# A change to a kernel

A Trainium2 kernel in raw Bass. Each change is traced through the code before it is run; then its result is given, and at the end why.

## The inputs

From the reference program:

~~~python
D_MODEL = 2048
BATCH = 1
SEQ = 512
DEPTH = 1
HEAD_DIM = 128
ATTN_HEADS = 8
ATTN_KV_HEADS = 2
ATTN_WIDTH = ATTN_HEADS * HEAD_DIM
KV_WIDTH = ATTN_KV_HEADS * HEAD_DIM
DN_HEADS = 8
DN_KEY_DIM = 128
DN_VAL_DIM = 128
DN_KEY_WIDTH = DN_HEADS * DN_KEY_DIM
DN_VAL_WIDTH = DN_HEADS * DN_VAL_DIM
MIX_WIDTH = ATTN_WIDTH + DN_VAL_WIDTH
N_DIR = 2
DN_QKV_WIDTH = 2 * DN_KEY_WIDTH + DN_VAL_WIDTH
IN_WIDTH = ATTN_WIDTH + 2 * KV_WIDTH + DN_QKV_WIDTH + DN_VAL_WIDTH + 2 * N_DIR * DN_HEADS
SHORT_CONV = 3
FFN_CONV = 3
D_FF = 5632
GRID_W = 64
ROPE_THETA = 10000.0
Q_BLOCK = 128
DN_CHUNK = 64
NORM_EPS = 1e-6
N_MOD = 6
kernel_name = "hymba_axial_gqa_gated_deltanet_convffn_adaln"
_drawn_inputs = setup_inputs
def setup_inputs(seed: int = 0) -> dict:
    key = jax.random.key(seed)
    ks = jax.random.split(key, 17)
    f32 = jnp.float32
    nrm = lambda k_, shape, s: jax.random.normal(k_, shape, f32) * s
    x = jax.random.normal(ks[0], (BATCH, SEQ, D_MODEL), f32)
    c = jax.random.normal(ks[1], (BATCH, D_MODEL), f32)
    w_ada = nrm(ks[2], (DEPTH, D_MODEL, N_MOD * D_MODEL), D_MODEL ** -0.5)
    b_ada = nrm(ks[3], (DEPTH, N_MOD * D_MODEL), 0.02)
    w_in = nrm(ks[4], (DEPTH, D_MODEL, IN_WIDTH), D_MODEL ** -0.5)
    attn_q_norm = 1.0 + nrm(ks[5], (DEPTH, HEAD_DIM), 0.02)
    attn_k_norm = 1.0 + nrm(ks[6], (DEPTH, HEAD_DIM), 0.02)
    dn_conv_w = nrm(ks[7], (DEPTH, SHORT_CONV, DN_QKV_WIDTH), SHORT_CONV ** -0.5)
    dn_A_log = jnp.log(jax.random.uniform(ks[8], (DEPTH, N_DIR, DN_HEADS), f32, 1.0, 16.0))
    dt = jnp.exp(jax.random.uniform(ks[9], (DEPTH, N_DIR, DN_HEADS), f32,
                                    float(np.log(1e-3)), float(np.log(1e-1))))
    dn_dt_bias = dt + jnp.log(-jnp.expm1(-dt))
    dn_norm_w = 1.0 + nrm(ks[10], (DEPTH, DN_VAL_DIM), 0.02)
    w_out = nrm(ks[11], (DEPTH, MIX_WIDTH, D_MODEL), MIX_WIDTH ** -0.5)
    w_up = nrm(ks[12], (DEPTH, D_MODEL, 2 * D_FF), D_MODEL ** -0.5)
    w_ffn_conv = nrm(ks[13], (DEPTH, FFN_CONV, 2 * D_FF), FFN_CONV ** -0.5)
    b_ffn_conv = nrm(ks[14], (DEPTH, 2 * D_FF), 0.02)
    w_down = nrm(ks[15], (DEPTH, D_FF, D_MODEL), D_FF ** -0.5)
    final_norm = 1.0 + nrm(ks[16], (D_MODEL,), 0.02)
    return {"x": x, "c": c, "w_ada": w_ada, "b_ada": b_ada, "w_in": w_in,
            "attn_q_norm": attn_q_norm, "attn_k_norm": attn_k_norm, "dn_conv_w": dn_conv_w,
            "dn_A_log": dn_A_log, "dn_dt_bias": dn_dt_bias, "dn_norm_w": dn_norm_w,
            "w_out": w_out, "w_up": w_up, "w_ffn_conv": w_ffn_conv, "b_ffn_conv": b_ffn_conv,
            "w_down": w_down, "final_norm": final_norm}
def setup_inputs(seed=0):
    import zlib
    import numpy as np
    out = dict(_drawn_inputs(seed))
    spreads = {}
    factors = {'attn_q_norm': 8.0,
     'attn_k_norm': 8.0,
     'dn_norm_w': 7.012,
     'b_ffn_conv': 4.912,
     'final_norm': 2.906}
    for name, (base, spread) in spreads.items():
        noise = np.random.default_rng([zlib.crc32(name.encode()), seed]).standard_normal(out[name].shape)
        drawn = base * np.exp(spread * noise) if base else spread * noise
        out[name] = __import__('jax').numpy.asarray(drawn.astype(out[name].dtype))
    for name, factor in factors.items():
        out[name] = (out[name] * factor).astype(out[name].dtype)
    return out
~~~

## The kernel

This version passes the check below. Parts that the changes do not touch are left out, as marked.

~~~python
from contextlib import ExitStack
import concourse.bass as bass
from concourse import mybir
ALU = mybir.AluOpType
ACT = mybir.ActivationFunctionType
AX = mybir.AxisListType
F32 = mybir.dt.float32
F32R = mybir.dt.float32r
BF16 = mybir.dt.bfloat16
P = 128
S = 512
DM = 2048
KT = DM // P
NB = S // P
HEADS = 8
KV_HEADS = 2
DFF = 5632
FT = DFF // P
CHUNKS = 4
FC = FT // CHUNKS
EPS = 1e-6
LOG_EXP = "natural_log_exp_and_others"
BIG = 1e30
UK = 8
# ... lines 25 to 29 left out
C_ID, C_ONE, C_EPS, C_ROT = 0, 128, 256, 258
# ... lines 31 to 41 left out
V_CONV = 115
V_FCONV = V_CONV + 72
V_FB = V_FCONV + 264
V_N = V_FB + 88
# ... lines 46 to 55 left out
    for d, (upto, after) in enumerate(((p <= f, p > f), (p >= f, p < f))):
# ... lines 57 to 78 left out
        self.sem, self.per = sem, per
    def after(self, i, k=None):
        return self.sem, i * self.per + (self.per if k is None else k)
def build(nc, A, out):
    ctx = ExitStack()
    with ctx:
        def sb(name, shape, dt=F32, where=ctx):
            return where.enter_context(nc.sbuf_tensor(name, shape, dt))
        def sem(name):
            return ctx.enter_context(nc.semaphore(name))
        def signal(name, per=1):
            return Signal(sem(name), per)
        act_hi = sb("act_hi", [P, KT, S], F32R)
# ... lines 92 to 96 left out
        act_lo = sb("act_lo", [P, KT, S], F32R)
        raw = [sb(f"raw{i}", [P, UK, P]) for i in range(2)]
        w_hi = [sb(f"w_hi{i}", [P, UK, P], F32R) for i in range(2)]
        w_lo = [sb(f"w_lo{i}", [P, UK, P], F32R) for i in range(2)]
        cst = sb("cst_sb", [P, C_N])
        col = sb("col", [P, V_N])
# ... lines 103 to 165 left out
        mh_hi = sb("mh_hi", [P, FC, S], F32R, mlp)
        mh_lo = sb("mh_lo", [P, FC, S], F32R, mlp)
        rstd = sb("rstd", [P, S], F32, mlp)
        gp = sb("gp", [P, 2, S + 2], F32, mlp)
        sb("after_gp", [P, 120], F32, mlp)
        cv = sb("cv", [P, 2, S], F32, mlp)
        prod = sb("prod", [P, S], F32, mlp)
        hn2 = sb("hn2", [P, 2, S], F32, mlp)
        hT = sb("hT", [P, KT, S], F32, mlp)
        sqacc = sb("sqacc", [P, S], F32, mlp)
        sq = sb("sq", [P, S], F32, mlp)
# ... lines 177 to 183 left out
        mhf_hi = mh_hi[:].rearrange("p t n -> p (t n)")
        mhf_lo = mh_lo[:].rearrange("p t n -> p (t n)")
        pw = [ctx.enter_context(nc.psum_tensor(f"pw{i}", [P, S], F32)) for i in range(2)]
        pdt = ctx.enter_context(nc.psum_tensor("pd", [P, 6, S], F32))
        pd = [pdt[:, i, :] for i in range(6)]
# ... lines 189 to 194 left out
        first_bank = [pw[0][:], pw[1][:], pd[0], pd[1], pd[2], pd[3]]
        summed_rows = [k for k in range(KT) if k not in TURNED_ROWS]
        def first_steps(j, k):
            return len(summed_rows) * j + summed_rows.index(k) + 1
        def first_turns(j, k):
            return len(TURNED_ROWS) * j + TURNED_ROWS.index(k) + 1
# ... lines 201 to 211 left out
        ones = cst[:, C_ONE:C_ONE + P]
# ... lines 213 to 215 left out
        w_in, w_out, w_up, w_down = A["w_in"][0], A["w_out"][0], A["w_up"][0], A["w_down"][0]
        HEAD0 = 8
        OUT0 = HEAD0 + 10 * HEADS
        MLP0 = OUT0 + 2 * KT
        MLP_PER = 4 * FC + 2 * KT
        raw_in = [sem(f"raw_in{i}") for i in range(2)]
        hi_made = signal("hi_made")
        lo_made = signal("lo_made")
        unit_used = signal("unit_used")
        tile_taken = signal("tile_taken")
        out_taken = signal("out_taken")
        up_taken = signal("up_taken")
        consts_in, x_loaded, rows_in, c_in = sem("consts_in"), sem("x_loaded"), sem("rows_in"), sem("c_in")
# ... lines 229 to 235 stand in the diff
        first_sum, first_out = signal("first_sum"), signal("first_out")
        ada_step = signal("ada_step", KT)
        ada_sum = signal("ada_sum")
        ada_out = signal("ada_out")
        block = ctx.enter_context(nc.Block())
        conv_step = signal("conv_step", 9)
        gcur_made = signal("gcur_made")
        gu_made = signal("gu_made", 2)
# ... lines 244 to 313 left out
        sq_made, sq_added = signal("sq_made", KT), signal("sq_added", KT)
        ssum, rstd_step, scale2_made = signal("ssum"), signal("rstd_step", 2), signal("scale2_made")
        sqacc_step = signal("sqacc_step")
        h2_step, h2_hi, h2_lo = signal("h2_step", KT), signal("h2_hi", KT), signal("h2_lo", KT)
        sqacc_again = signal("sqacc_again")
        fconv_step = signal("fconv_step", 6)
        fsilu, fprod = signal("fsilu"), signal("fprod")
        mh_hi_made, mh_lo_made = signal("mh_hi_made"), signal("mh_lo_made")
# ... lines 322 to 324 left out
        TAPS = 3
        @block.sync
        def _(sp):
            sp.dma_start(cst[:, 0:C_FIRST], A["shape_constants"][:, 0:C_FIRST]).then_inc(consts_in, 16)
            sp.dma_start(rows[0:16, 5, :], A["c"].rearrange("o (n p) -> (o n) p", p=P)).then_inc(c_in, 16)
            for b in range(NB):
                sp.dma_start(x_in[:, b, :], A["x"][0, b * P:(b + 1) * P, :]).then_inc(x_loaded, 16)
            sp.dma_start(cst[:, C_FIRST:C_N], A["shape_constants"][:, C_FIRST:C_N]).then_inc(more_in, 16)
            sp.dma_start(wba, w_in[:, COL_BA:COL_BA + 32].rearrange("(k p) n -> p k n", p=P)).then_inc(ba_in, 16)
            def load(slot, u, src, n_k, first=False):
                if not first:
                    sp.wait_ge(lo_made.sem, u - 1)
                sp.dma_start(raw[slot][:, 0:n_k, :], src.rearrange("(k p) n -> p k n", p=P)).then_inc(raw_in[slot], 16)
            def tile(u, w, column, first=False):
                for j in range(2):
                    load(j, u + j, w[j * UK * P:(j + 1) * UK * P, bass.ds(column, P)], UK, first)
            def first_unit(u):
                rows_of = lambda k0, k1: w_in[k0 * P:k1 * P, :]
                if u >= 9 and u % 3 != 1:
                    k0 = 12 if u == 9 else 14
                    src, dst = rows_of(k0, k0 + 2)[:, COL_KA:COL_KA + 4 * P], raw[u % 2][:].rearrange("p (k t) n -> p k (t n)", t=4)
                elif u < 9 and u % 3 < 2:
                    c0 = (COL_KA, COL_VA)[u % 3]
                    src, dst = rows_of(4 * (u // 3), 4 * (u // 3) + 4)[:, c0:c0 + 2 * P], \
                        raw[u % 2][:].rearrange("p (k t) n -> p k (t n)", t=2)
                else:
                    src, dst = rows_of(4 * (u // 3), 4 * (u // 3) + 4), None
                if u >= 2:
                    sp.wait_ge(lo_made.sem, u - 1)
                if dst is not None:
                    sp.dma_start(dst, src.rearrange("(k p) n -> p k n", p=P)).then_inc(raw_in[u % 2], 16)
                    return
                by_tile = raw[u % 2][:].rearrange("p (k t) n -> p k t n", t=2)
                for t, (c0, landed) in enumerate(((COL_K, raw_in[u % 2]), (COL_Q, q_in))):
                    sp.dma_start(by_tile[:, :, t, :], src[:, c0:c0 + P].rearrange("(k p) n -> p k n", p=P)).then_inc(landed, 16)
            for u in range(12):
                first_unit(u)
            for t, c0 in ((2, COL_V), (3, COL_QA), (4, COL_Z)):
                tile(HEAD0 + 2 * t, w_in, c0)
            with sp.Fori(2, HEADS + 1) as after:
                for t, c0 in enumerate((COL_K, COL_Q, COL_V, COL_QA, COL_Z)):
                    tile(HEAD0 - 10 + 10 * after + 2 * t, w_in, after * P + (c0 - P))
            out_rows = w_out.rearrange("(k g p) n -> g p k n", g=2, p=P)
            for g in range(2):
                with sp.Fori(0, KT // 2) as i:
# ... lines 370 to 383 stand in the diff
            for b in range(NB):
                for i, scaled in enumerate((scaled_v, scaled_a)):
                    sp.wait_ge(scaled.sem, b + 1)
                    sp.dma_start(out[0, b * P:(b + 1) * P, i * half:(i + 1) * half], otok[:, b, i * half:(i + 1) * half]) \
                        .then_inc(stored, 16)
            sp.wait_ge(stored, 2 * 16 * NB)
        def at(t, i, width=S):
            return t[:, bass.ds(i * width, width)]
        @block.gpsimd
        def _(pool):
            for j, (k0, k1) in enumerate(PIECES):
                for k in range(KT):
                    slot, landed, _ = first_slot(j, k)
# ... lines 397 to 402 left out
                    pool.dma_start(slot.rearrange("p (s n) -> p s n", s=2), rows_k[:, :, k0 * P:k1 * P]).then_inc(landed, 16)
# ... lines 404 to 406 left out
            def ada_load(h, k, first=False):
                if not (first and k < 2):
                    pool.wait_ge(ada_step.sem, h * KT + k - 1)
                pool.dma_start(ada_w[k % 2][:], A["w_ada"][0, k * P:(k + 1) * P, bass.ds((4 + h) * ADA_W, ADA_W)]) \
                    .then_inc(ada_in[k % 2], 16)
            def head(h, first=False):
                loads = {0: (2,), 1: (3,), 2: (4,), 3: (5, 6), 4: (7, 8), 5: (9, 10), 6: (11, 12, 13, 14, 15)}
                ada_load(h, 0, first)
                ada_load(h, 1, first)
                for n in range(LEVELS):
# ... lines 417 to 423 left out
                    nc.gpsimd.tensor_tensor(LTm, CT, mask, ALU.mult).then_inc(lm_made.sem, 1)
# ... lines 425 to 436 left out
        def _(act):
# ... lines 438 to 450 left out
            def split(q, slot, ahead=True):
                act.wait_ge(raw_in[slot], 16 * (q + 1))
                if ahead:
                    act.wait_ge(unit_used.sem, 2 * q + slot - 1)
                nc.scalar.activation(w_hi[slot][:], raw[slot][:], ACT.Copy).then_inc(hi_made.sem, 1)
            def evacuate(h, t, first=False):
                act.wait_ge(unit_used.sem, HEAD0 + 10 * h + 2 * t + 2)
# ... lines 458 to 463 left out
                nc.scalar.activation(dst, pw[t % 2][:], ACT.Copy).then_inc(tile_taken.sem, 1)
            act.wait_ge(*c_sum.after(0))
            nc.scalar.activation(cond[:], pd[3][:, 0:KT], ACT.Silu).then_inc(cond_made.sem, 1)
            nc.scalar.preload_act_table_set(LOG_EXP)
            act.wait_ge(*gate_row_sum.after(0))
            nc.scalar.activation(gates[:, 0, :], pd[2][:, 0:16], ACT.Copy).then_inc(gates_made.sem, 1)
# ... lines 470 to 477 left out
            nc.scalar.activation(nrm[:, 1, :], nrm[:, 0, :], ACT.Ln, scale=1.0 / DM, bias=eps1).then_inc(x_rstd.sem, 1)
# ... lines 479 to 486 left out
            for m in range(KT):
                act.wait_ge(*xt_sum.after(0, m + 1))
                nc.scalar.activation(x_feat[:, m, :], pd[m % 4], ACT.Copy).then_inc(x_turned.sem, 1)
# ... lines 490 to 492 left out
            for j, (k0, k1) in enumerate(PIECES):
                act.wait_ge(*first_out.after(j))
                for m in range(k0, k1):
                    nc.scalar.activation(act_hi[:, m, :], x_feat[:, m, :], ACT.Identity, scale=mod[:, 16 + m:17 + m],
                                         bias=mod[:, m:m + 1]).then_inc(hn_hi.sem, 1)
                    if m >= 2:
                        act.wait_ge(*hn_lo.after(0, m - 1))
                    nc.scalar.activation(hn_tmp[m % 2], x_feat[:, m, :], ACT.Identity, scale=mod[:, 16 + m:17 + m],
                                         bias=mod[:, m:m + 1]).then_inc(hn_full.sem, 1)
# ... lines 502 to 556 left out
            def head(h, first=False, out=False):
# ... lines 558 to 573 left out
                nc.scalar.activation(sqa, at(mixedf, h), ACT.Square).then_inc(sq_done.sem, 1)
                nc.scalar.activation(at(mixedf, HEADS + h), at(mixedf, HEADS + h), ACT.Silu).then_inc(silu_done.sem, 1)
                for part in (0, 1, 2):
                    act.wait_ge(*conv_step.after(h, 3 * (part + 1)))
                    nc.scalar.activation(act3[:, part, :], act3[:, part, :], ACT.Silu).then_inc(silu_done.sem, 1)
                    if part < 2:
                        act.wait_ge(*silu_done.after(h, part + 2))
                        nc.scalar.activation(tmp[:, part, :], act3[:, part, :], ACT.Square).then_inc(sq_done.sem, 1)
# ... lines 582 to 587 left out
                for i, (bank, scale, eps) in enumerate(((3, 1.0, eps1), (5, float(P), eps128), (2, 1.0 / P, eps1))):
                    act.wait_ge(*ss_sum.after(h, i + 1))
                    nc.scalar.activation(rstds[i], pd[bank], ACT.Ln, scale=scale, bias=eps).then_inc(ln_done.sem, 1)
# ... lines 591 to 600 left out
                for i, (to, bank) in enumerate(((ktf, pd[2]), (vtf, pd[0]))):
                    act.wait_ge(*tr_sum.after(h, i + 1))
                    nc.scalar.activation(to, bank, ACT.Copy).then_inc(tok_done.sem, 1)
# ... lines 604 to 607 left out
                def turned(b):
                    act.wait_ge(*pt_sum.after(h, b + 1))
                    nc.scalar.activation(PT[:, :, b * P:(b + 1) * P], blocks(pd[0]), ACT.Copy).then_inc(pt_taken.sem, 1)
                def level(n):
# ... lines 612 to 617 left out
                    nc.scalar.activation(Zf, zb, ACT.Copy).then_inc(z_taken.sem, 1)
# ... lines 619 to 642 left out
                nc.scalar.activation(two(TT), pd23, ACT.Copy).then_inc(tt_taken.sem, 1)
                def new_value(c):
                    nc.scalar.activation(vh[:, 0, :], pd[0][:, c * P:(c + 1) * P], ACT.Copy).then_inc(vf_made.sem, 1)
# ... lines 646 to 648 left out
                nc.scalar.activation(two(WT[:]), pd23, ACT.Copy).then_inc(wt_taken.sem, 1)
# ... lines 650 to 660 left out
                nc.scalar.activation(tmp[:, 1, :], pd[2], ACT.Ln, scale=1.0 / P, bias=eps1).then_inc(onorm.sem, 1)
                act.wait_ge(*onorm.after(h, 2))
                nc.scalar.activation(tmp[:, 1, :], tmp[:, 1, :], ACT.Exp, scale=-0.5).then_inc(onorm.sem, 1)
            head(0, first=True)
            with act.Fori(1, HEADS - 1) as h:
# ... lines 666 to 671 left out
            for m in range(10, KT):
                split((OUT0 + m + 1) // 2, (m + 1) % 2)
                for t in range(3 * (m - 10), min(3 * (m - 9), KT)):
                    act.wait_ge(*x2_sum.after(0, t + 1))
                    nc.scalar.activation(hT[:, t, :], pd[t % 6], ACT.Copy).then_inc(x2_taken.sem, 1)
                take_sum(m)
            def square(m):
                act.wait_ge(out_taken.sem, m + 1)
# ... lines 680 to 689 stand in the diff
                act.wait_ge(*rstd_step.after(i, 1))
                nc.scalar.activation(rstd[:], rstd[:], ACT.Exp, scale=-0.5).then_inc(rstd_step.sem, 1)
            inverse_rms(0)
            act.wait_ge(out_taken.sem, KT)
            nc.scalar.activation(gp[:, :, 0:1], cst[:, C_ZERO:C_ZERO + 2].unsqueeze(2), ACT.Copy).then_inc(up_taken.sem, 1)
            nc.scalar.activation(gp[:, :, S + 1:S + 2], cst[:, C_ZERO:C_ZERO + 2].unsqueeze(2), ACT.Copy).then_inc(up_taken.sem, 1)
            for m in range(KT):
# ... lines 697 to 705 stand in the diff
                        act.wait_ge(unit_used.sem, 2 * pair + 2 * part + 2)
                        act.wait_ge(fconv_step.sem, 6 * n + 3 * part + 3)
                        nc.scalar.activation(gp[:, part, 1:S + 1], pw[part][:], ACT.Copy).then_inc(up_taken.sem, 1)
                    split(pair + 1, 0)
                    up(0)
                    split(pair + 1, 1)
                    act.wait_ge(fconv_step.sem, 6 * n + 9)
                    nc.scalar.activation(cv[:, 0, :], cv[:, 0, :], ACT.Silu).then_inc(fsilu.sem, 1)
                    split(pair + 2, 0)
                    up(1)
                    split(pair + 2, 1)
                    act.wait_ge(*fprod.after(n))
                    act.wait_ge(unit_used.sem, 2 * base)
                    nc.scalar.activation(at(mhf_hi, f), prod[:], ACT.Copy).then_inc(mh_hi_made.sem, 1)
                def down(m, j=None):
                    split(base + 2 * FC + m + 1, 0)
# ... lines 722 to 732 stand in the diff
                        for j in range(2):
                            down(2 * i + j, j)
                else:
                    with act.Fori(0, KT) as m:
                        down(m)
            def turned(m, j):
# ... lines 739 to 745 stand in the diff
                turned(KT - 2 + j, j)
            act.wait_ge(*ssum.after(1))
            nc.scalar.activation(nrm[:, 1, :], pd[0][:, 0:NB], ACT.Ln, scale=1.0 / DM, bias=eps1).then_inc(rstd_step.sem, 1)
            act.wait_ge(*rstd_step.after(1, 1))
            nc.scalar.activation(nrm[:, 2, :], nrm[:, 1, :], ACT.Exp, scale=-0.5).then_inc(rstd_step.sem, 1)
            act.wait_ge(*rstd_step.after(1))
            act.wait_ge(fin_taken.sem, KT)
            for b in range(NB):
# ... lines 754 to 756 left out
        def _(dve):
            V = nc.vector
            def low(q, slot):
                dve.wait_ge(hi_made.sem, 2 * q + slot + 1)
                V.tensor_tensor(w_lo[slot][:], raw[slot][:], w_hi[slot][:].bitcast(F32), ALU.subtract).then_inc(lo_made.sem, 1)
            def first_add(j, k):
                acc = first_accumulator(j)
                n = first_steps(j, k)
                w, landed, value = first_slot(j, k)
                dve.wait_ge(landed, value)
                if k == 0:
# ... lines 768 to 771 left out
                    V.tensor_scalar(acc, w, cond[:, k:k + 1], None, ALU.mult).then_inc(first_step.sem, 1)
                else:
                    dve.wait_ge(first_step.sem, n - 1)
                    V.scalar_tensor_tensor(acc, w, cond[:, k:k + 1], acc, ALU.mult, ALU.add).then_inc(first_step.sem, 1)
            def first_columns(j):
# ... lines 777 to 779 left out
                V.tensor_tensor(mod[:, k0:k1], pd[5][:, 0:n], col[:, V_BADA + k0:V_BADA + k1], ALU.add)
                V.scalar_tensor_tensor(mod[:, 16 + k0:16 + k1], pd[5][:, n:2 * n], 1.0, col[:, V_BADA + 16 + k0:V_BADA + 16 + k1],
                                       ALU.add, ALU.add).then_inc(first_out.sem, 1)
            def ada_one(h, k):
                w = ada_w[k % 2][:]
                dve.wait_ge(ada_in[k % 2], 16 * (8 * h + k // 2 + 1))
                if k == 0:
                    V.tensor_scalar(ada_acc[:], w, cond[:, k:k + 1], None, ALU.mult).then_inc(ada_step.sem, 1)
                else:
                    dve.wait_ge(ada_step.sem, KT * h + k)
                    V.scalar_tensor_tensor(ada_acc[:], w, cond[:, k:k + 1], ada_acc[:], ALU.mult, ALU.add).then_inc(ada_step.sem, 1)
            def ada_columns(h):
                dve.wait_ge(*ada_sum.after(h))
                V.tensor_tensor(at(mod, h + 4, 8), pd[5][:, 0:8], at(col, h + 4, 8), ALU.add).then_inc(ada_out.sem, 1)
            def normed(m):
                dve.wait_ge(*hn_hi.after(0, m + 1))
                dve.wait_ge(*hn_full.after(0, m + 1))
                V.tensor_tensor(act_lo[:, m, :], hn_tmp[m % 2], act_hi[:, m, :].bitcast(F32), ALU.subtract).then_inc(hn_lo.sem, 1)
            dve.wait_ge(*cond_made.after(0))
            lows = ({12: 0, 14: 1}, {6: 2, 10: 3, 14: 4}, {6: 5, 10: 6, 14: 7}, {8: 8, 12: 9, 14: 10}, {12: 11})
            for j, (k0, k1) in enumerate(PIECES):
                for k in summed_rows:
                    first_add(j, k)
                    if j == 0 and k == 6:
                        dve.wait_ge(*cols_sum.after(0))
                        V.tensor_copy(col[:, 0:443], pd[0][:, 0:443]).then_inc(cols_made.sem, 1)
                        V.tensor_copy(col[:, 443:V_N], pd[1][:, 0:V_N - 443]).then_inc(cols_made.sem, 1)
                    if k in lows[j]:
                        low(lows[j][k] // 2, lows[j][k] % 2)
                    if j == 1 and k == 13:
                        dve.wait_ge(*ba_split.after(0, 1))
                        V.tensor_tensor(wba_lo[:], wba, wba_hi[:].bitcast(F32), ALU.subtract).then_inc(ba_split.sem, 1)
# ... lines 812 to 830 left out
            V.scalar_tensor_tensor(flat(1), t_x, 0.0, log_x, ALU.max, ALU.add).then_inc(gate_v.sem, 1)
            dve.wait_ge(*gate_v.after(0, 3))
            V.scalar_tensor_tensor(four(flat(1)), four(flat(1)), -1.0, gates[:, 1, :].unsqueeze(1).broadcast_to([P, NB, 16]),
                                   ALU.mult, ALU.mult).then_inc(gate_v.sem, 1)
            V.scalar_tensor_tensor(t_b, t_b, 0.0, log_b, ALU.min, ALU.subtract).then_inc(gate_v.sem, 1)
# ... lines 836 to 839 left out
            def kv_rotated(g):
                dve.wait_ge(*kv_rot.after(g))
                V.tensor_tensor(rotsin, pd[1], sinT, ALU.mult).then_inc(kv_step.sem, 1)
                V.tensor_tensor(ka[:, g, :], ka[:, g, :], cosT, ALU.mult).then_inc(kv_step.sem, 1)
                dve.wait_ge(*kv_step.after(g, 3))
                V.tensor_tensor(ka[:, g, :], ka[:, g, :], rotsin, ALU.add).then_inc(kv_step.sem, 1)
# ... lines 846 to 869 left out
            def head(h, first=False, out=False):
# ... lines 871 to 941 left out
                def level(n):
                    dve.wait_ge(*a_sum.after(h, n))
                    for d in range(2):
                        part = alternate(Tf[d], 1 << n)[:, :, d]
# ... lines 946 to 983 left out
                V.tensor_tensor(EG[:], EG[:], both(act3[:, 1, :]), ALU.mult).then_inc(qd_made.sem, 1)
# ... lines 985 to 987 left out
                V.tensor_scalar(at(mixedf, h), pd[1], 1.0, None, ALU.mult).then_inc(av_taken.sem, 1)
                spread = ktok[:].unsqueeze(1).broadcast_to([P, 2, NB, P])
                dve.wait_ge(*tok_done.after(h, 1))
                V.tensor_tensor(kg, spread, factor(3), ALU.mult).then_inc(kg_made.sem, 1)
                V.tensor_tensor(kd, spread, factor(2), ALU.mult).then_inc(kd_made.sem, 1)
                s(7)
                ada_next(11)
                for c in range(NB):
# ... lines 996 to 1002 left out
                    for d in range(2):
                        if c < NB - 1:
# ... lines 1005 to 1008 left out
                            else:
                                dve.wait_ge(*state_made.after(h, 2 * (c - 1) + d + 1))
                                V.scalar_tensor_tensor(st[:, d, :], st[:, d, :], glast[:, d, cc:cc + 1], pd[2 + d][:, 0:P],
                                                       ALU.mult, ALU.add).then_inc(state_made.sem, 1)
# ... lines 1013 to 1016 left out
                V.scalar_tensor_tensor(act3[:, 1, :], pd[4], col[:, V_DNW:V_DNW + 1], tmp[:, 1, :],
                                       ALU.mult, ALU.mult).then_inc(mix_step.sem, 1)
                dve.wait_ge(*mix_step.after(h, 1))
                V.tensor_tensor(at(mixedf, HEADS + h), act3[:, 1, :], at(mixedf, HEADS + h), ALU.mult).then_inc(mix_step.sem, 1)
            head(0, first=True)
            with dve.Fori(1, HEADS - 1) as h:
# ... lines 1023 to 1027 left out
            V.tensor_scalar(mod[:, 64:80], mod[:, 64:80], 1.0, None, ALU.add).then_inc(scale2_made.sem, 1)
            dve.wait_ge(*mx_lo.after(0))
            V.memset(sqacc[:], 0.0).then_inc(sqacc_step.sem, 1)
            def residual(unit_end, m, bank, gate):
                dve.wait_ge(unit_used.sem, unit_end)
                V.scalar_tensor_tensor(at(hTf, m), bank, mod[:, bass.ds(gate + m, 1)], at(hTf, m), ALU.mult, ALU.add) \
                    .then_inc(out_taken.sem, 1)
            def add_square(m):
                dve.wait_ge(sq_made.sem, m + 1)
                dve.wait_ge(sqacc_step.sem, 1 + m)
                V.tensor_tensor(sqacc[:], sqacc[:], sq[:], ALU.add).then_inc(sqacc_step.sem, 1)
            def add_sum(t):
                dve.wait_ge(*x2_taken.after(0, t + 1))
                dve.wait_ge(sums_taken.sem, t + 1)
                V.scalar_tensor_tensor(hT[:, t, :], sums[t], mod[:, 32 + t:33 + t], hT[:, t, :], ALU.mult, ALU.add) \
                    .then_inc(sums_added.sem, 1)
            for m in range(10, KT):
                low((OUT0 + m + 1) // 2, (m + 1) % 2)
                for t in range(max(0, 3 * (m - 11)), 3 * (m - 10)):
                    if t < 12:
                        add_sum(t)
            low((OUT0 + KT) // 2, 1)
# ... lines 1050 to 1061 stand in the diff
                dve.wait_ge(*h2_hi.after(0, m + 1))
                V.scalar_tensor_tensor(act_lo[:, m, :], hn2[:, m % 2, :], mod[:, 48 + m:49 + m], act_hi[:, m, :].bitcast(F32),
                                       ALU.add, ALU.subtract).then_inc(h2_lo.sem, 1)
            for m in range(KT):
                if m >= 2:
                    dve.wait_ge(*h2_lo.after(0, m - 1))
                V.scalar_tensor_tensor(hn2[:, m % 2, :], hT[:, m, :], mod[:, 64 + m:65 + m], rstd[:], ALU.mult, ALU.mult) \
# ... lines 1069 to 1124 stand in the diff
            chunk(CHUNKS - 1, last=True)
            dve.wait_ge(*rstd_step.after(1))
            dve.wait_ge(fin_taken.sem, KT)
            for b in range(NB):
                left = otok[:, b, 0:DM // 2]
                V.tensor_scalar(left, left, nrm[:, 2, b:b + 1], None, ALU.mult).then_inc(scaled_v.sem, 1)
        @block.tensor
        def _(pe):
            M, TR = pe.matmul, pe.transpose
            def out_part(g, q, slot, ks):
                if ks[0] == 0:
                    pe.wait_ge(lo_made.sem, 2 * q + slot + 1)
                for k in ks:
                    t = OUT_TILES[g][k]
                    M(pw[slot][:], w_hi[slot][:, k, :], act_hi[:, t, :], start=k == 0, stop=False)
                    M(pw[slot][:], w_hi[slot][:, k, :], act_lo[:, t, :], start=False, stop=False)
                    ins = M(pw[slot][:], w_lo[slot][:, k, :], act_hi[:, t, :], start=False, stop=k == UK - 1)
                if ks[-1] == UK - 1:
                    ins.then_inc(unit_used.sem, 1)
            def part(q, slot, ks, bank, n_k=UK, k0=None, hi=act_hi, lo=act_lo, ready=None):
                k0 = slot * UK if k0 is None else k0
                ks = range(n_k) if ks is None else ks
                if ks[0] == 0:
                    pe.wait_ge(lo_made.sem, 2 * q + slot + 1)
                for k in ks:
                    if ready:
                        pe.wait_ge(*ready(k0 + k))
                    first, last = slot == 0 and k == 0, slot == 1 and k == n_k - 1
                    M(bank, w_hi[slot][:, k, :], hi[:, k0 + k, :], start=first, stop=False)
                    M(bank, w_hi[slot][:, k, :], lo[:, k0 + k, :], start=False, stop=False)
                    ins = M(bank, w_lo[slot][:, k, :], hi[:, k0 + k, :], start=False, stop=last)
                if ks[-1] == n_k - 1:
                    ins.then_inc(unit_used.sem, 1)
# ... lines 1158 to 1170 left out
            def whole(q, bank, n_k=(UK, UK), hi=act_hi, lo=act_lo, ready=None):
                part(q, 0, None, bank, n_k=n_k[0], k0=0, hi=hi, lo=lo, ready=ready)
                part(q, 1, None, bank, n_k=n_k[1], k0=n_k[0], hi=hi, lo=lo, ready=ready)
# ... lines 1174 to 1184 left out
            M(pd[2][:, 0:32], ones[0:1, :], arow, start=True, stop=True).then_inc(gate_row_sum.sem, 1)
# ... lines 1186 to 1196 left out
            def first_turned(j, k):
                w, landed, value = first_slot(j, k)
                pe.wait_ge(landed, value)
# ... lines 1200 to 1219 left out
            def first_unit(u, k0, k1, end=True):
                if k0 % 4 == 0 or u % 3 != 1:
                    pe.wait_ge(lo_made.sem, u + 1)
                s = u % 2
                tiles = (0, 1, 2, 3) if u in (9, 11) else ((0, 1), (2, 3), (4, 5))[u % 3 if u < 9 else 2]
                base = 4 * (u // 3) if u not in (9, 11) else k0
# ... lines 1226 to 1305 left out
            def head(h, g, first=False, out=False):
# ... lines 1307 to 1445 left out
                for c in range(NB):
                    at_block = (c, NB - 1 - c)
                    if c:
# ... lines 1449 to 1452 left out
                        for d, cc in enumerate(at_block):
                            M(blk(pd[4], cc), st[:, d, :], blk(EG[:, d, :], cc), start=False, stop=True, skip_group_check=True)
                    for d, cc in enumerate(at_block):
                        pe.wait_ge(*new_made[d].after(h, c + 1))
                        if c < NB - 1:
                            M(pd[2 + d][:, 0:P], kd[:, d, cc, :], vh[:, d, :], start=True, stop=True).then_inc(s_sum.sem, 1)
                    for d, cc in enumerate(at_block):
                        ins = M(blk(pd[4], cc), vh[:, d, :], DD[:, d, cc, :], start=c == 0 and d == 0, stop=True,
# ... lines 1461 to 1465 left out
                M(pd[2], ones, tmp[:, 0, :], start=True, stop=True).then_inc(sso_sum.sem, 1)
            head(0, 0, first=True)
            with pe.Fori(1, HEADS // 2) as h:
                head(h, 0)
            with pe.Fori(HEADS // 2, HEADS - 1) as h:
# ... lines 1471 to 1473 left out
            for m in range(10, KT):
                pe.wait_ge(sums_taken.sem, m - 1)
                out_part(0, (OUT0 + m) // 2, m % 2, range(UK))
# ... lines 1477 to 1482 left out
                    for b in range(NB):
                        ins = TR(pd[t % 6][:, b * P:(b + 1) * P], xs[:, t % X_SLOTS, b, :], ident)
                    ins.then_inc(x2_sum.sem, 1)
            pe.wait_ge(*mx_lo.after(0))
            for m in range(2):
                pe.wait_ge(sums_taken.sem, KT - 1 + m)
                out_part(1, (OUT0 + KT) // 2, m, range(UK))
            with pe.Fori(1, KT // 2) as i:
# ... lines 1491 to 1506 stand in the diff
                    pe.wait_ge(out_taken.sem, KT * (c + 1) + m - 1)
                    pe.wait_ge(mh_lo_made.sem, FC * c + 6)
# ... lines 1509 to 1515 stand in the diff
                    down(0, 0)
                    down(1, 1)
                with pe.Fori(1 if last else 0, KT // 2) as i:
                    for j in range(2):
                        down(2 * i + j, j)
                        if last:
                            turn_back(2 * i + j - 2, j)
            chunk(0, first=True)
            with pe.Fori(1, CHUNKS - 1) as c:
                chunk(c)
            chunk(CHUNKS - 1, last=True)
# ... lines 1527 to 1533 stand in the diff
_INS = ["x", "c", "w_ada", "b_ada", "w_in", "attn_q_norm", "attn_k_norm", "dn_conv_w", "dn_A_log", "dn_dt_bias",
        "dn_norm_w", "w_out", "w_up", "w_ffn_conv", "b_ffn_conv", "w_down", "final_norm"]
def kernel(**inputs):
    import numpy as np
    import concourse.bacc as bacc
    from concourse.bass_utils import run_bass_kernel_spmd
    nc = bacc.Bacc("TRN2", target_bir_lowering=False, num_devices=1)
# ... lines 1541 to 1551 left out
~~~

## The check

Each version is built for the chip and then run in the instruction-level simulator with its race detector on. The run must end, and the outputs must be finite and agree with the reference within bounds. A version can fail by a data race, a semaphore race, a deadlock, NaN or inf, wrong values, a read of memory that it has not written, or a refusal by the build. The simulator fills memory that was never written with NaN and refuses most reads of bytes that still belong to an earlier tile.

## Change 1, to the kernel above

~~~diff
--- before.py
+++ after.py
@@ -229,7 +229,7 @@
         x2_in, stored, ba_in, small_in = [sem(f"x2_in{i}") for i in range(X_SLOTS)], sem("stored"), sem("ba_in"), sem("small_in")
         lvl_in = [sem(f"lvl_in{i}") for i in range(2)]
         ada_in = [sem(f"ada_in{i}") for i in range(2)]
-        q_in = sem("q_in")
+        q_in, up_in = sem("q_in"), [sem(f"up_in{i}") for i in range(2)]
         summed_in = [sem(f"summed_in{i}") for i in range(len(summed_slots))]
         turned_in = [sem(f"turned_in{i}") for i in range(2)]
         first_step, first_gemv = signal("first_step"), signal("first_gemv")
@@ -370,14 +370,23 @@
                     for j in range(2):
                         sp.wait_ge(lo_made.sem, OUT0 + KT * g - 1 + 2 * i + j)
                         sp.dma_start(raw[j][:], out_rows[g][:, :, bass.ds((2 * i + j) * P, P)]).then_inc(raw_in[j], 16)
-            with sp.Fori(0, CHUNKS) as c:
-                with sp.Fori(0, FC) as f:
+            def chunk(c, first=0):
+                with sp.Fori(first, FC) as f:
                     for part in range(2):
                         tile(MLP0 + MLP_PER * c + 4 * f + 2 * part, w_up, part * DFF + (c * FC + f) * P)
                 with sp.Fori(0, KT) as m:
                     u = MLP0 + MLP_PER * c + 4 * FC + 2 * m
                     for j, (k0, n_k) in enumerate(((0, 6), (6, FC - 6))):
                         load(j, u + j, w_down[bass.ds((c * FC + k0) * P, n_k * P), bass.ds(m * P, P)], n_k)
+            for i in range(4):
+                sp.wait_ge(lo_made.sem, MLP0 + i - 1)
+                by_tile = raw[i % 2][:].rearrange("p (k t) n -> p k t n", t=2)
+                for t, landed in enumerate((raw_in[i % 2], up_in[i % 2])):
+                    rows_i = w_up[4 * i * P:4 * (i + 1) * P, t * DFF:t * DFF + P]
+                    sp.dma_start(by_tile[:, :, t, :], rows_i.rearrange("(k p) n -> p k n", p=P)).then_inc(landed, 16)
+            chunk(0, first=1)
+            with sp.Fori(1, CHUNKS) as c:
+                chunk(c)
             for j in range(2):
                 load(j, MLP0 + CHUNKS * MLP_PER + j, w_down[0:UK * P, 0:P], UK)
             half = DM // 2
@@ -680,10 +689,14 @@
                 act.wait_ge(sqacc_step.sem, 1 + m)
                 nc.scalar.activation(sq[:], at(hTf, m), ACT.Square).then_inc(sq_made.sem, 1)
             split((OUT0 + KT) // 2, 1)
-            with act.Fori(0, KT // 2) as i:
+            with act.Fori(0, KT // 2 - 1) as i:
                 for j in range(2):
                     split((OUT0 + KT) // 2 + i + 1, j)
                     square(2 * i + j)
+            for j in range(2):
+                act.wait_ge(up_in[j], 16)
+                split(MLP0 // 2, j)
+                square(KT - 2 + j)
             def inverse_rms(i):
                 act.wait_ge(*ssum.after(i))
                 nc.scalar.activation(rstd[:], pd[0], ACT.Ln, scale=1.0 / DM, bias=eps1).then_inc(rstd_step.sem, 1)
@@ -697,9 +710,23 @@
                 act.wait_ge(*h2_step.after(0, m + 1))
                 nc.scalar.activation(act_hi[:, m, :], hn2[:, m % 2, :], ACT.Identity, bias=mod[:, 48 + m:49 + m]) \
                     .then_inc(h2_hi.sem, 1)
-            def chunk(c, last=False):
+                if m in (6, 10):
+                    act.wait_ge(up_in[(6, 10).index(m)], 32)
+                    split(MLP0 // 2 + 1, (6, 10).index(m))
+            def first_up(part):
+                act.wait_ge(unit_used.sem, MLP0 + 4)
+                nc.scalar.activation(gp[:, part, 1:S + 1], pw[part][:], ACT.Copy).then_inc(up_taken.sem, 1)
+            split(MLP0 // 2 + 2, 0)
+            first_up(0)
+            first_up(1)
+            split(MLP0 // 2 + 2, 1)
+            act.wait_ge(fconv_step.sem, 9)
+            nc.scalar.activation(cv[:, 0, :], cv[:, 0, :], ACT.Silu).then_inc(fsilu.sem, 1)
+            act.wait_ge(*fprod.after(0))
+            nc.scalar.activation(mh_hi[:, 0, :], prod[:], ACT.Copy).then_inc(mh_hi_made.sem, 1)
+            def chunk(c, first=0, last=False):
                 base = MLP0 // 2 + MLP_PER // 2 * c
-                with act.Fori(0, FC) as f:
+                with act.Fori(first, FC) as f:
                     n = FC * c + f
                     pair = base + 2 * f
                     def up(part):
@@ -722,11 +749,12 @@
                     split(base + 2 * FC + m + 1, 1)
                     if last:
                         act.wait_ge(out_taken.sem, KT * CHUNKS + m + 1)
-                        act.wait_ge(sqacc_step.sem, KT + 1 + m)
+                        act.wait_ge(sqacc_step.sem, KT + m)
                         nc.scalar.activation(sq[:], at(hTf, m), ACT.Square).then_inc(sq_made.sem, 1)
                         if j is not None:
                             turned(m - 2, j)
                 if last:
+                    nc.scalar.preload_act_table_set(LOG_EXP)
                     down(0)
                     down(1)
                     with act.Fori(1, KT // 2) as i:
@@ -739,7 +767,8 @@
                 act.wait_ge(fin_sum.sem, m + 1)
                 nc.scalar.activation(otok[:, :, bass.ds(m * P, P)], pd[1 + j].rearrange("p (b n) -> p b n", n=P), ACT.Copy) \
                     .then_inc(fin_taken.sem, 1)
-            with act.Fori(0, CHUNKS - 1) as c:
+            chunk(0, first=1)
+            with act.Fori(1, CHUNKS - 1) as c:
                 chunk(c)
             chunk(CHUNKS - 1, last=True)
             for j in range(2):
@@ -1050,12 +1079,17 @@
             for t in range(12, KT):
                 add_sum(t)
             dve.wait_ge(*sums_added.after(0))
-            with dve.Fori(0, KT // 2) as i:
+            def out_tile(i, j, last=False):
+                m = 2 * i + j
+                low((OUT0 + KT) // 2 + i + 1, j)
+                residual(OUT0 + KT + m + 1, m, pw[j][:], 32)
+                if not last:
+                    add_square(m)
+            with dve.Fori(0, KT // 2 - 1) as i:
                 for j in range(2):
-                    m = 2 * i + j
-                    low((OUT0 + KT) // 2 + i + 1, j)
-                    residual(OUT0 + KT + m + 1, m, pw[j][:], 32)
-                    add_square(m)
+                    out_tile(i, j)
+            out_tile(KT // 2 - 1, 0)
+            out_tile(KT // 2 - 1, 1, last=True)
             dve.wait_ge(*rstd_step.after(0))
             dve.wait_ge(*scale2_made.after(0))
             def h2_low(m):
@@ -1069,56 +1103,66 @@
                     .then_inc(h2_step.sem, 1)
                 if m:
                     h2_low(m - 1)
+                if m in (8, 12):
+                    low(MLP0 // 2 + 1, (8, 12).index(m))
             h2_low(KT - 1)
             V.memset(cv[:, 0, 0:1], 0.0).then_inc(fconv_step.sem, 3)
             V.memset(cv[:, 1, 0:1], 0.0).then_inc(fconv_step.sem, 3)
-            def chunk(c, last=False):
+            def convolve(n, part):
+                w = [col[:, bass.ds(V_FCONV + 2 * FT * j + part * FT + n, 1)] for j in range(TAPS)]
+                bias = col[:, bass.ds(V_FB + part * FT + n, 1)]
+                dve.wait_ge(up_taken.sem, 2 * n + part + 3)
+                V.tensor_scalar(cv[:, part, :], gp[:, part, 0:S], w[0], bias, ALU.mult, ALU.add) \
+                    .then_inc(fconv_step.sem, 1)
+                for j in (1, 2):
+                    dve.wait_ge(fconv_step.sem, 6 * n + 6 + 3 * part + j)
+                    V.scalar_tensor_tensor(cv[:, part, :], gp[:, part, j:j + S], w[j], cv[:, part, :], ALU.mult, ALU.add) \
+                        .then_inc(fconv_step.sem, 1)
+            def gated(n, f):
+                dve.wait_ge(*fsilu.after(n))
+                dve.wait_ge(*fconv_step.after(n + 1))
+                V.tensor_tensor(prod[:], cv[:, 0, :], cv[:, 1, :], ALU.mult).then_inc(fprod.sem, 1)
+                dve.wait_ge(*mh_hi_made.after(n))
+                V.tensor_tensor(at(mhf_lo, f), prod[:], at(mhf_hi, f).bitcast(F32), ALU.subtract) \
+                    .then_inc(mh_lo_made.sem, 1)
+            low(MLP0 // 2 + 2, 0)
+            convolve(0, 0)
+            low(MLP0 // 2 + 2, 1)
+            convolve(0, 1)
+            gated(0, 0)
+            def chunk(c, first=0, last=False):
                 base = MLP0 // 2 + MLP_PER // 2 * c
-                with dve.Fori(0, FC) as f:
+                with dve.Fori(first, FC) as f:
                     n = FC * c + f
                     pair = base + 2 * f
-                    def convolve(part):
-                        w = [col[:, bass.ds(V_FCONV + 2 * FT * j + part * FT + n, 1)] for j in range(TAPS)]
-                        bias = col[:, bass.ds(V_FB + part * FT + n, 1)]
-                        dve.wait_ge(up_taken.sem, 2 * n + part + 3)
-                        V.tensor_scalar(cv[:, part, :], gp[:, part, 0:S], w[0], bias, ALU.mult, ALU.add) \
-                            .then_inc(fconv_step.sem, 1)
-                        for j in (1, 2):
-                            dve.wait_ge(fconv_step.sem, 6 * n + 6 + 3 * part + j)
-                            V.scalar_tensor_tensor(cv[:, part, :], gp[:, part, j:j + S], w[j], cv[:, part, :], ALU.mult, ALU.add) \
-                                .then_inc(fconv_step.sem, 1)
                     low(pair + 1, 0)
-                    convolve(0)
+                    convolve(n, 0)
                     low(pair + 1, 1)
                     low(pair + 2, 0)
-                    convolve(1)
+                    convolve(n, 1)
                     low(pair + 2, 1)
-                    dve.wait_ge(*fsilu.after(n))
-                    dve.wait_ge(*fconv_step.after(n + 1))
-                    V.tensor_tensor(prod[:], cv[:, 0, :], cv[:, 1, :], ALU.mult).then_inc(fprod.sem, 1)
-                    dve.wait_ge(*mh_hi_made.after(n))
-                    V.tensor_tensor(at(mhf_lo, f), prod[:], at(mhf_hi, f).bitcast(F32), ALU.subtract) \
-                        .then_inc(mh_lo_made.sem, 1)
+                    gated(n, f)
                 def down(m, j, reused=True):
                     low(base + 2 * FC + m + 1, 0)
                     low(base + 2 * FC + m + 1, 1)
                     residual(2 * base + 4 * FC + 2 * m + 2, m, pw[j][:], 80)
                     if last:
-                        dve.wait_ge(sq_made.sem, KT + m + 1)
-                        dve.wait_ge(sqacc_step.sem, KT + 1 + m)
-                        V.tensor_tensor(sqacc[:], sqacc[:], sq[:], ALU.add).then_inc(sqacc_step.sem, 1)
                         if reused:
                             dve.wait_ge(fin_sum.sem, m - 1)
                         dve.wait_ge(out_taken.sem, KT * CHUNKS + m + 1)
                         V.tensor_scalar(hn2[:, j, :], at(hTf, m), col[:, bass.ds(V_FN + m, 1)], None, ALU.mult) \
                             .then_inc(fin_made.sem, 1)
+                        dve.wait_ge(sq_made.sem, KT + m + 1)
+                        dve.wait_ge(sqacc_step.sem, KT + m)
+                        V.tensor_tensor(sqacc[:], sqacc[:], sq[:], ALU.add).then_inc(sqacc_step.sem, 1)
                 if last:
                     down(0, 0, reused=False)
                     down(1, 1, reused=False)
                 with dve.Fori(1 if last else 0, KT // 2) as i:
                     for j in range(2):
                         down(2 * i + j, j)
-            with dve.Fori(0, CHUNKS - 1) as c:
+            chunk(0, first=1)
+            with dve.Fori(1, CHUNKS - 1) as c:
                 chunk(c)
             V.memset(sqacc[:], 0.0).then_inc(sqacc_again.sem, 1)
             dve.wait_ge(*sqacc_again.after(0))
@@ -1491,16 +1535,32 @@
                 for j in range(2):
                     pe.wait_ge(out_taken.sem, 2 * i + j - 1)
                     out_part(1, (OUT0 + KT) // 2 + i, j, range(UK))
-            pe.wait_ge(sqacc_step.sem, KT + 1)
+            pe.wait_ge(sqacc_step.sem, KT)
             pe.wait_ge(*x2_taken.after(0))
-            M(pd[0], ones, sqacc[:], start=True, stop=True).then_inc(ssum.sem, 1)
+            M(pd[0], ones, sqacc[:], start=True, stop=False)
+            pe.wait_ge(sq_made.sem, KT)
+            M(pd[0], ones, sq[:], start=False, stop=True).then_inc(ssum.sem, 1)
+            def first_up():
+                pe.wait_ge(out_taken.sem, KT)
+                pe.wait_ge(up_taken.sem, 2)
+                for i in range(4):
+                    pe.wait_ge(lo_made.sem, MLP0 + i + 1)
+                    for k in range(4):
+                        m = 4 * i + k
+                        pe.wait_ge(*h2_lo.after(0, m + 1))
+                        for t in range(2):
+                            w = 2 * k + t
+                            M(pw[t][:], w_hi[i % 2][:, w, :], act_hi[:, m, :], start=m == 0, stop=False)
+                            M(pw[t][:], w_hi[i % 2][:, w, :], act_lo[:, m, :], start=False, stop=False)
+                            ins = M(pw[t][:], w_lo[i % 2][:, w, :], act_hi[:, m, :], start=False, stop=m == KT - 1)
+                    ins.then_inc(unit_used.sem, 1)
             def chunk(c, first=False, last=False):
                 base = MLP0 // 2 + MLP_PER // 2 * c
-                def up(f, ready=None):
+                def up(f):
                     for j in range(2):
                         pe.wait_ge(out_taken.sem, KT * (c + 1) - 1 + j)
                         pe.wait_ge(up_taken.sem, 2 * (FC * c + f) + j + 1)
-                        whole(base + 2 * f + j, pw[j][:], ready=ready if j == 0 else None)
+                        whole(base + 2 * f + j, pw[j][:])
                 def down(m, j):
                     q, bank = base + 2 * FC + m, pw[j][:]
                     pe.wait_ge(up_taken.sem, 2 * FC * (c + 1) + 1 + j)
@@ -1509,7 +1569,7 @@
                     part(q, 0, None, bank, n_k=6, k0=0, hi=mh_hi, lo=mh_lo)
                     part(q, 1, None, bank, n_k=FC - 6, k0=6, hi=mh_hi, lo=mh_lo, ready=lambda k: (mh_lo_made.sem, FC * c + k + 1))
                 if first:
-                    up(0, ready=lambda k: h2_lo.after(0, k + 1))
+                    first_up()
                 with pe.Fori(1 if first else 0, FC) as f:
                     up(f)
                 if last:
@@ -1527,7 +1587,7 @@
             for j in range(2):
                 pe.wait_ge(fin_taken.sem, KT - 3 + j)
                 turn_back(KT - 2 + j, j)
-            pe.wait_ge(sqacc_step.sem, 2 * KT + 1)
+            pe.wait_ge(sqacc_step.sem, 2 * KT)
             for b in range(NB):
                 ins = M(pd[0][:, b:b + 1], sqacc[:, b * P:(b + 1) * P], ones[:, 0:1], start=True, stop=True)
             ins.then_inc(ssum.sem, 1)
~~~

### Trace

1. Hunks in order.
- Semaphores: a pair `up_in` is added.
- SP: units 120 to 123 become mixed tiles (raw[0/1], `raw_in`, `up_in`); `chunk(0, first=1)` is peeled.
- ScalarE, out loop: 7 trips, then a tail that waits `up_in`. Splits of unit pair 61 move into the h2 loop at m=6 and 10. f=0 is peeled (gp, cv, mh_hi).
- ScalarE, last chunk: the wait becomes `KT + m`, and a table preload is added.
- VectorE: the last `add_square` is dropped; lows of pair 61 move to m=8 and 12; f=0 is peeled; the sqacc add moves after hn2.
- TensorE: ssum takes sqacc plus sq in pd[0]; `first_up` runs on pw[0] and pw[1]; the final count is 2*KT.

2. Constants: OUT0=8+80=88, MLP0=120, FC=11, MLP_PER=44+32=76, `(OUT0+KT)//2`=52.

3. Loads. For i=0, `sp.wait_ge(lo_made.sem, MLP0 + i - 1)` is 119, so unit 118, the last one in raw[0], has been lowered. i=1 waits 120, i=2 waits 121, i=3 waits 122. `by_tile[:, :, t, :]` takes four row tiles of part t, so slot index is 2k+t over 8 entries. Rows 4i*128 to 4(i+1)*128 and columns 0 and DFF cover both tiles in full after four units. Each unit adds 16 to raw_in and 16 to up_in. `chunk(0, first=1)` starts at unit 124 with wait 123, which continues the count.

4. Can one half of a slot be read before it lands? `split(60, j)` waits raw_in 16*61 and, just before, up_in[j] 16. `split(61, j)` waits raw_in 16*62 and up_in 32. DMAs complete in no queue order, but each half has its own semaphore. Unit 122's DMA needs lo_made 121, which follows hi_made 121 and so the first up_in wait. No mixture of increments can satisfy the 16.

5. Out tail. ScalarE's loop i=0..6 splits q=53..59; the tail splits 60 and squares m=14, 15. VectorE's i=0..6 plus two `out_tile(7, ·)` lower the same pairs. residual(14) waits unit_used 119, residual(15) waits 120. square(15) waits sqacc_step 16 = memset 1 + adds 0..14, and add 14 is still made. This agrees.

6. ssum. TensorE waits sqacc_step 16, so sqacc holds squares 0..14. It multiplies with stop=False, waits sq_made 16, and adds sq (square 15). All sixteen squares are counted once. Both operands are F32 in SBUF, and the output is one 512-column bank. Who overwrites sq next? ScalarE in the last chunk, after its own ssum wait in `inverse_rms(0)`. VectorE's later memset of sqacc follows rstd_step, which follows ssum.
VectorE no longer waits for sq_made 16; does its read of hT[15] follow residual(15)? The chain is out_taken 16, square(15), sq_made, ssum, rstd_step, VectorE's wait. It is closed.

7. h2 loop and a possible deadlock. At m=6 ScalarE needs unit_used 121, i.e. unit 120 on TensorE, which needs lo_made 121, h2_lo 1..4, out_taken 16 and up_taken 2. VectorE gives h2_lo 4 in its m=4 trip, with h2_hi 4 already made. At m=10 unit_used 122 needs h2_lo 8, from VectorE's m=8 trip, where `h2_low(7)` stands before `low(61,0)`. That low waits hi_made 123, made at ScalarE's m=6. `low(61,1)` at m=12 waits hi_made 124, made at m=10. h2_low(11) before it needs h2_hi 12, made at m=11, which ScalarE reaches. No cycle.

8. `first_up` on TensorE. m=4i+k runs 0..15, start at m=0 and stop at m=15 for each of two separate banks, so no cleared bits are shared. pw[0] and pw[1] are free by out_taken 16. w_lo[0] for unit 122 is rewritten after hi_made 123, and ScalarE had waited unit_used 121. The increments bring unit_used to 124.

9. ScalarE f=0. `split(62,0)` waits unit_used 123, reached with h2_lo 12 and lo_made 123. `first_up(0)` and `(1)` wait 124 and raise up_taken to 3 and 4; TensorE's up(1) waits exactly 3 and 4. The gp interior is disjoint from the zero columns, and n=0 has no earlier reader. Silu waits fconv_step 9 = 6 + 3. Product, mh_hi, mh_lo follow fsilu 1, fconv_step 12, fprod 1, mh_hi_made 1. The removed `unit_used 2*base` = 120 is implied by 124.

10. The removed wait `fconv_step.sem, 6 * n + 3 * part + 3` also tied the cv memset to up_taken. Is cv[:,0,0:1] now ordered? The memset and `V.tensor_scalar(cv[:, part, :]...)` are both VectorE writes, with `low(62,0)` between them. Neither hi_made 125 nor up_taken 3 depends on the memset. It is a same-engine write after write with no read between. The Trainium skill's VectorE page says the next op does not start until the pipe empties, and warns that this does not make a read-after-write safe. That warning is about a read, and here none occurs before the overwrite; the page also says that an unheld op starts earlier. The page does not settle write-after-write, so some risk stays. For part 1, `convolve(0,0)` waits fconv_step 7 and 8, beyond the memsets' 6.

11. Steady loop. At f=1, n=1: pair=62, splits and lows of 63 and 64, convolve waits up_taken 5 and 6, evacuation waits fconv_step 9 and 12. Pair 62 was split and lowered before. For f=10 the pair is 80, splits reach 82 = base+2*FC, as down(0) expects.

12. Last chunk. sqacc_step enters at 16. m=0 waits 16, m=1 waits 17, m=15 waits 31; the total is 32 = 2*KT. The memset is covered by `sqacc_again`. In the new order VectorE waits fin_sum m-1 before its add. turn_back(m-2) on TensorE needs fin_made from trip m-2. Its bank is freed by ScalarE's earlier turned calls; the exact wait in turn_back is left out. Square(m) waits only add m-1, so no circle through sq_made. hn2 still waits out_taken.

13. The preload sits after the last Silu; what follows is Copy, Square, Ln, Exp and Identity. LOG_EXP names the exp and ln set, and ScalarE's page puts copy in every set. The preload call itself is already used earlier.

14. Forecast: the counts, tile layouts and chains close. The riskiest new access is the TensorE read of sq, closed by `pe.wait_ge(sq_made.sem, KT)` and ScalarE's ssum wait. The residual doubt is the one-column overwrite of cv after its memset, a race only if the detector demands a semaphore between two in-order VectorE writes. A pass is the likelier result.

Verdict before the run: it passes the check (chance of passing: 76 in 100).

### Result

The version failed with a data race.

~~~text
RaceCondition: Single-core race (core 0)
WRITE(cv) without proper synchronization with prior op WRITE(cv) which is DVE instruction #1073, but this WRITE is only synchronized with DVE instructions through #1072.
Prior Instruction I-3856 : DVE Memset out=[dt.float32@cv_set:[[1024, 128], [1, 1]]] mode=Const constant=0  update:S[fconv_step]+=3
Current Instruction I-3861 : DVE TensorScalarPtr wait:S[up_taken]>=3 out=[dt.float32@cv_set:[[1024, 128], [1, 512]]] in=[dt.float32@gp_set:[[1028, 128], [1, 512]], dt.float32@col_set+187:[[539, 128], [1, 1]], dt.float32@col_set+451:[[539, 128], [1, 1]]] op0=AluOpType.mult reverse0=False op1=AluOpType.add reverse1=False apply_transpose=False is_tensor_scalar_addr=False is_scalar_tensor_tensor=False is_tensor_tensor_scan=False negate_second_output=False  update:S[fconv_step]++1
~~~

## Trying a fix

Step 10 of the trace found it: Memset I-3856 writes `cv[:, 0, 0:1]`, and TensorScalarPtr I-3861, the first tap of `convolve(0, 0)`, overwrites it after waiting only for `up_taken` 3. The peeled path needs VectorE to wait for the two memsets' `fconv_step` count, 6.

~~~diff
--- before.py
+++ after.py
@@ -1127,4 +1127,5 @@
                     .then_inc(mh_lo_made.sem, 1)
             low(MLP0 // 2 + 2, 0)
+            dve.wait_ge(fconv_step.sem, 6)
             convolve(0, 0)
             low(MLP0 // 2 + 2, 1)
~~~

The two memsets give exactly 3 + 3 = 6 before any tap adds, so the wait orders both columns before the first tap and cannot block. Later counts 7, 8, 9 and 12 stay as they are. The increments it does not count come after it in VectorE's order. The remaining risk is a second fault hidden so far, in the moved splits, the split `ssum` or the last chunk's new `sqacc_step` counts, whose chains appear closed. Chance of passing: 84 in 100.

The patched version passed the check.

The passing run confirms the new wait and shows no second fault; the patched version was not run on a chip. The patch cures the fault and keeps the whole change. "needs VectorE to wait for the two memsets' `fconv_step` count, 6" asks too much: the first tap of part 0 overwrites only the first memset's column, so 3 would do, and part 1 was ordered already. The wait could also stand inside `convolve`.

## Why change 1 failed

The rule, from the message, is that program order on VectorE does not order two overlapping writes: the later one needs a wait that counts the increment of the earlier one or of a VectorE compute instruction after it, on VectorE or through another engine, or an explicit drain between the two. In the kernel before the change, ScalarE waited for `6 * n + 3 * part + 3`, which is 3 and 6 at n=0, before it raised `up_taken`. The peeled `first_up` dropped this.

On a chip harm is unlikely (not run): the Trainium skill's VectorE page measures stale same-engine reads between adjacent ops, removed by one intervening op. Here the second memset stands between the two writes. The page measures no write after write.

The trace in hindsight. Step 10 found the right pair and the dropped wait, then left the matter as "some risk stays", and step 14 rated a race possible "only if the detector demands a semaphore between two in-order VectorE writes".

What was assumed is that in-order issue might satisfy the checker. The printed code spoke against that: `fconv_step` gets +3 from each memset, and the old ScalarE wait at n=0 asked for exactly 3 and 6. At n=0 no convolve has yet read gp, so these waits protect nothing but the memset order.

Step 10's closure of part 1 holds by the counts 7 and 8; the patched run does not test it alone, since its wait for 6 covers both memsets. Step 14's "riskiest new access", the read of sq, was a safe place; the overwrite of cv deserved that rank.

To carry over. When a loop's first trip is peeled, evaluate each dropped wait at that trip and ask which earlier write it ordered through another engine. Under this checker, two overlapping VectorE writes need a semaphore wait or chain, or an explicit drain, even with other compute instructions between them.
